# A change to a kernel

A Trainium2 kernel in raw Bass. Each change is traced through the code before it is run; then its result is given, and at the end why.

## The inputs

From the reference program:

~~~python
D_MODEL = 1024
BATCH = 1
SEQ = 512
DEPTH = 2
DEC_BATCH = 8
DEC_SEQ = 8
PAST_LEN = 256
PAGE_SIZE = 128
N_HEADS_A = 8
HEAD_DIM_A = 64
WIDTH_A = N_HEADS_A * HEAD_DIM_A
Q_BLOCK = 128
WIDTH_B = 512
N_BLOCKS_B = 8
BLOCK_B = WIDTH_B // N_BLOCKS_B
CONV_B = 4
LRU_C = 8.0
WIDTH_C = 512
CONV_C = 3
N_BRANCH = 3
FFN_HIDDEN = 2816
RMS_EPS = 1e-6
IN_SIZES = (WIDTH_A, WIDTH_A, WIDTH_A, N_HEADS_A, WIDTH_B, WIDTH_B, WIDTH_C, WIDTH_C, WIDTH_C, N_BRANCH * D_MODEL)
N_IN = 3 * WIDTH_A + N_HEADS_A + 2 * WIDTH_B + 3 * WIDTH_C + N_BRANCH * D_MODEL
N_MIX = WIDTH_A + WIDTH_B + WIDTH_C
kernel_name = 'fox_rglru_shortconv_macaron_step'
~~~

The reference program's inputs, by name, type and shape:

~~~text
x_prompt: float32 [1, 512, 1024]
x_sample: float32 [8, 8, 1024]
cache_k: float32 [20, 2, 128, 8, 64]
cache_v: float32 [20, 2, 128, 8, 64]
cache_logf: float32 [20, 2, 128, 8]
state_lru_h: float32 [8, 2, 512]
state_lru_conv: float32 [8, 2, 3, 512]
state_sc_conv: float32 [8, 2, 2, 512]
page_table: int32 [8, 2]
ffn1_norm: float32 [2, 1024]
ffn1_w_in: float32 [2, 1024, 5632]
ffn1_w_out: float32 [2, 2816, 1024]
mix_norm: float32 [2, 1024]
w_in: float32 [2, 1024, 7176]
b_forget: float32 [2, 8]
q_norm: float32 [2, 64]
k_norm: float32 [2, 64]
lru_conv_w: float32 [2, 4, 512]
lru_conv_b: float32 [2, 512]
lru_wa: float32 [2, 8, 64, 64]
lru_ba: float32 [2, 512]
lru_wx: float32 [2, 8, 64, 64]
lru_bx: float32 [2, 512]
lru_lambda: float32 [2, 512]
sc_conv_w: float32 [2, 3, 512]
w_branch: float32 [2, 1536, 1024]
w_out: float32 [2, 1024, 1024]
ffn2_norm: float32 [2, 1024]
ffn2_w_in: float32 [2, 1024, 5632]
ffn2_w_out: float32 [2, 2816, 1024]
~~~

## The kernel

This version passes the check below. Parts that the changes do not touch are left out, as marked.

~~~python
from contextlib import ExitStack
import concourse.bass as bass
import numpy as np
from concourse import mybir
F32 = mybir.dt.float32
F32R = mybir.dt.float32r
BF16 = mybir.dt.bfloat16
I32 = mybir.dt.int32
ALU = mybir.AluOpType
ACT = mybir.ActivationFunctionType
AX = mybir.AxisListType
P = 128
D = 1024
KD = D // P
DEPTH = 2
SEQ = 512
QB = SEQ // P
SB, ST = 8, 8
NS = SB * ST
N = SEQ + NS
HF = N // 2
H, HD = 8, 64
PAIRS = H // 2
WID = 512
FFN = 2816
EPS = 1e-6
PAGE = 128
NPG = 2
PAST = NPG * PAGE
N_IN = 3 * WID + H + 2 * WID + 3 * WID + 3 * D
COL_Q, COL_K, COL_V, COL_F = 0, WID, 2 * WID, 3 * WID
COL_BX = COL_F + H
COL_BY, COL_SB, COL_SC, COL_SX, COL_G = (COL_BX + WID * n for n in range(1, 6))
CONV_B, CONV_C = 4, 3
HB_, HC_ = CONV_B - 1, CONV_C - 1
STEP_B, STEP_C = HB_ + ST, HC_ + ST
UB, UC = HB_ + SEQ + SB * STEP_B, HC_ + SEQ + SB * STEP_C
XB, XCW = UB - HB_, UC - HC_
SB0, SC0 = HB_ + SEQ, HC_ + SEQ
R_CW, R_CB, R_BA, R_BX, R_LAM, R_SW, R_H0, R_CS, R_SS, NR = 0, 4, 5, 6, 7, 8, 11, 19, 43, 59
O_HP, O_CP, O_SP, O_HS, O_CS, O_SS, NO = 0, 1, 4, 6, 14, 38, 54
C_ID, C_ONE, C_BONE, C_IND, C_MREP, C_REP, C_SEL, C_M12 = 0, 128, 256, 384, 896, 960, 1088, 1104
C_KEEP = 1106
C_MD, C_MS = C_KEEP, C_KEEP + P
NCONST = C_KEEP + 2 * P
NEG = -1e30
F_W = 2 * H
class Stage:
    def __init__(self, plan, steps, units, tiles):
        assert steps == 1 or (units % 2 == 0 and tiles % 4 == 0)
        self.steps, self.units, self.tiles = steps, units, tiles
        self.first_unit, self.first_tile = plan["units"], plan["tiles"]
        plan["units"] += steps * units
        plan["tiles"] += steps * tiles
        self.plan = plan
    def slot(self, k):
        return (self.first_tile + k) % 4
    def turn(self, k, layer, step=0):
        whole = self.plan["layer_tiles"] // 4
        return layer * whole + step * (self.tiles // 4) + (self.plan["before"] + self.first_tile + k) // 4
    def unit(self, k, layer, step=0):
        return layer * self.plan["layer_units"] + step * self.units + self.first_unit + k
    def unit_slot(self, k):
        return (self.first_unit + k) % 2
AHEAD = 3
PRE_TILES = 12
# ... lines 67 to 69 left out
    def ffn(name):
        s[name + "norm"] = Stage(plan, 1, 0, 1)
        s[name] = []
        for pairs in (4, 4, 3):
            s[name].append((Stage(plan, pairs, 2, 4), Stage(plan, 2, 2, 4), 2 * pairs))
# ... lines 75 to 87 left out
def sequences(buf, first, step, at, n):
    return buf[:, first:first + SB * step].rearrange("p (s c) -> p s c", c=step)[:, :, at:at + n]
def one_each(buf, at):
    return buf[:, SB0:SB0 + SB * STEP_B].rearrange("p (s c) -> p s c", c=STEP_B)[:, :, at]
def build(nc, t_in, t_out):
    S, plan = make_plan()
    with ExitStack() as ctx:
        ctx.enter_context(nc.allow_non_contiguous_dma(reason="one value per partition: forget biases"))
        def sem(name):
            return ctx.enter_context(nc.semaphore(name))
        def sb(name, shape, dt=F32, where=ctx):
            return where.enter_context(nc.sbuf_tensor(name, shape, dt))
        ps = [ctx.enter_context(nc.psum_tensor(f"ps{i}", [P, 2, 512], F32)) for i in range(4)]
        x = sb("x", [P, KD, N])
        hh = sb("hh", [P, KD, N], F32R)
        hl = sb("hl", [P, KD, N], F32R)
        wraw = sb("wraw", [P, 2, KD * 256])
        whi = sb("whi", [P, 2, KD * P], F32R)
        wlo = sb("wlo", [P, 2, KD * P], F32R)
# ... lines 107 to 112 left out
        gain = sb("gain", [P, 26])
# ... lines 114 to 118 left out
        eps = sb("eps", [P, 2])
# ... lines 120 to 125 left out
        tmp = [sb(f"tmp{i}", [P, UB + 1]) for i in range(7)]
        ident = const[:, C_ID:C_ID + P]
        ones = const[:, C_ONE:C_ONE + P]
        bones = const[:, C_BONE:C_BONE + P]
# ... lines 130 to 143 left out
                kv = sb("kv", [P, SB * NPG, P], F32, m2)
                kpt = sb("kpt", [P, SB * PAST], F32, m2)
                prob = [sb(f"prob{i}", [P, 10 * P], F32, m2) for i in range(2)]
                probt = sb("probt", [P, 10 * P], F32, m2)
                probs = sb("probs", [P, 3 * P], F32, m2)
                probst = sb("probst", [P, 3 * P], F32, m2)
                qp = sb("qp", [P, N], F32, m2)
                kp = sb("kp", [P, N], F32, m2)
# ... lines 152 to 160 left out
                vp = sb("vp", [P, 5, P], F32, m2)
# ... lines 162 to 176 left out
        filled = [sem(f"filled{i}") for i in range(4)]
        freed = [sem(f"freed{i}") for i in range(4)]
# ... lines 179 to 189 left out
        qk_squared, qk_ready = sem("qk_squared"), sem("qk_ready")
        conv_in, xc_ready = sem("conv_in"), sem("xc_ready")
        max_ready, exp_ready, prob_ready = sem("max_ready"), sem("exp_ready"), sem("prob_ready")
        pv_done, vp_ready = sem("pv_done"), sem("vp_ready")
        gates_ready, root_in, root_ready = sem("gates_ready"), sem("root_in"), sem("root_ready")
        f_ready = sem("f_ready")
        oh_ready, o_ready = sem("oh_ready"), sem("o_ready")
        merged_ready, mh_ready, m_ready = sem("merged_ready"), sem("mh_ready"), sem("m_ready")
        y_stored = sem("y_stored")
        def wait_apart(eng, what, value):
            if not isinstance(value, int):
                value = eng.snap(value)
                eng.compute_val(value)
            eng.wait_ge(pre_done, 1)
            eng.wait_ge(what, value)
        def cols(k):
            return ps[k][:, :, 0:HF]
        def two(ap):
            return ap.rearrange("p (b n) -> p b n", b=2)
        def raw_tile(u, j, rowwise=False):
            if rowwise:
                return wraw[:, u, j * 4 * P:(j + 1) * 4 * P].rearrange("p (k c) -> p k c", c=P)
            return wraw[:, u, :].rearrange("p (k c) -> p k c", c=256)[:, :, j * P:(j + 1) * P]
        def split_tile(buf, j, rowwise=False):
            n = 4 if rowwise else KD
            return buf[:, j, 0:n * P].rearrange("p (k c) -> p k c", c=P)
        def ahead(st, k):
            k2 = k + 2
            rowwise = st is S["pair"] and k2 in (6, 7)
            return k2 // 2, k2 % 2, rowwise
        block = ctx.enter_context(nc.Block())
        @block.sync
        def _(sp):
# ... lines 223 to 243 left out
            def load(st, k, L, i, *parts):
                n = st.unit(k, L, i)
                u = st.unit_slot(k)
                sp.wait_ge(lo_ready, n * 2 - 2 + AHEAD)
                at = 0
                for name, k0, kc, c0, nc_ in parts:
                    src = t_in[name].rearrange("l (k p) n -> l p k n", p=P)[bass.ds(L, 1), :, k0:k0 + kc, bass.ds(c0, nc_)]
                    width = sum(q[4] for q in parts)
                    dst = wraw[:, u, 0:KD * width].rearrange("p (k c) -> p k c", c=width)[:, 0:kc, at:at + nc_]
                    sp.dma_start(dst, src.rearrange("l p k n -> p (l k) n")).then_inc(unit_loaded[u], 32 // len(parts))
                    at += nc_
            def ffn(name, L):
                w1, w2 = name + "_w_in", name + "_w_out"
                done = 0
                for st_in, st_out, kc in S[name]:
                    with sp.Fori(0, st_in.steps) as i:
                        load(st_in, 0, L, i, (w1, 0, KD, i * 256 + done * P, 256))
                        load(st_in, 1, L, i, (w1, 0, KD, i * 256 + (done * P + FFN), 256))
                    with sp.Fori(0, 2) as i:
                        for k in range(2):
                            load(st_out, k, L, i, (w2, done, kc, i * 512 + 256 * k, 256))
                    done += kc
            sp.wait_ge(pages_loaded, 16)
            with sp.Fori(0, DEPTH) as L:
# ... lines 268 to 277 left out
                for s in range(SB):
                    for g in range(NPG):
                        page = sp.value_load(pages[0:1, s * NPG + g:s * NPG + g + 1], min_val=0, max_val=t_in["cache_k"].shape[0] - 1)
                        src = t_in["cache_logf"][bass.ds(page, 1), bass.ds(L, 1), :, :].rearrange("a b t h -> (a b t) h")
                        sp.dma_start(lfp[:, g, s * H:(s + 1) * H], src).then_inc(lfp_loaded, 16)
                pr = S["pair"]
                with sp.Fori(0, PAIRS) as p:
                    def pages_of(name):
                        for s in range(SB):
                            for g in range(NPG):
                                page = sp.value_load(pages[0:1, s * NPG + g:s * NPG + g + 1], min_val=0, max_val=t_in["cache_k"].shape[0] - 1)
                                src = t_in[name].rearrange("a l t h d -> a l t (h d)")[bass.ds(page, 1), bass.ds(L, 1), :, bass.ds(p * P, P)]
                                sp.dma_start(kv[:, s * NPG + g, :], src.rearrange("a b t n -> (a b t) n")).then_inc(kv_loaded, 16)
                    load(pr, 0, L, p, ("w_in", 0, KD, p * P + COL_Q, P), ("w_in", 0, KD, p * P + COL_K, P))
                    load(pr, 1, L, p, ("w_in", 0, KD, p * P + COL_BX, P), ("w_in", 0, KD, p * P + COL_BY, P))
                    wait_apart(sp, filled[pr.slot(20)], pr.turn(20, L, p) - 5)
                    pages_of("cache_k")
                    load(pr, 2, L, p, ("w_in", 0, KD, p * P + COL_SC, P), ("w_in", 0, KD, p * P + COL_SX, P))
                    wait_apart(sp, filled[pr.slot(3)], pr.turn(3, L, p) + 1)
                    pages_of("cache_v")
                    load(pr, 3, L, p, ("w_in", 0, KD, p * P + COL_SB, P))
                    sp.wait_ge(filled[pr.slot(12)], pr.turn(12, L, p) + 1)
                    for j, name in enumerate(("lru_wa", "lru_wx")):
                        for e in range(2):
                            src = t_in[name][bass.ds(L, 1), bass.ds(p * 2 + e, 1), :, :].rearrange("a b i j -> (a b i) j")
                            sp.dma_start(wab[HD * e:HD * (e + 1), j, HD * e:HD * (e + 1)], src).then_inc(wab_loaded, 16)
                mg = S["merge"]
                with sp.Fori(0, mg.steps) as i:
# ... lines 306 to 328 left out
        def _(pe):
            def wait_psum(st, k, L, i=0):
                pe.wait_ge(freed[st.slot(k)], st.turn(k, L, i))
            def wait_weights(st, w, L, i=0):
                pe.wait_ge(lo_ready, st.unit(0, L, i) * 2 + (w + 1 + AHEAD))
            def project(slot, w, chunks, rhs_hi, rhs_lo, start=True, stop=True):
                for c, k in enumerate(chunks):
                    for half in range(2):
                        span = slice(half * HF, half * HF + HF)
                        out = ps[slot][:, half, 0:HF]
                        wh, wl = whi[:, w % 2, c * P:(c + 1) * P], wlo[:, w % 2, c * P:(c + 1) * P]
                        pe.matmul(out, wh, rhs_hi[:, k, span], start=(start and c == 0), stop=False)
                        pe.matmul(out, wh, rhs_lo[:, k, span], start=False, stop=False)
                        last = pe.matmul(out, wl, rhs_hi[:, k, span], start=False, stop=(stop and c == len(chunks) - 1))
                return last
            def plain(st, k, w, chunks, rhs_hi, rhs_lo, L, i=0):
                wait_weights(st, w, L, i)
                wait_psum(st, k, L, i)
                project(st.slot(k), w, chunks, rhs_hi, rhs_lo).then_inc(filled[st.slot(k)], 1)
            def norm(st, n, L):
                pe.wait_ge(sq_added, L * 24 + 8 * (n + 1))
                wait_psum(st, 0, L)
                for half in range(2):
                    last = pe.matmul(ps[st.slot(0)][:, half, 0:HF], ones, tmp[6][:, half * HF:half * HF + HF],
                                     start=True, stop=True)
                last.then_inc(filled[st.slot(0)], 1)
# ... lines 355 to 388 left out
            with pe.Fori(0, DEPTH) as L:
# ... lines 390 to 437 left out
                with pe.Fori(0, PAIRS) as p:
                    it = L * PAIRS + p
                    plain(pr, 0, 0, range(KD), hh, hl, L, p)
                    plain(pr, 1, 1, range(KD), hh, hl, L, p)
                    pe.wait_ge(kv_loaded, it * 512 + 256)
                    for k in (2, 3):
                        wait_psum(pr, k, L, p)
                        for g in range(8):
                            last = pe.transpose(ps[pr.slot(k)][:, g // 4, (g % 4) * P:(g % 4 + 1) * P], kv[:, (k - 2) * 8 + g, :], ident)
                        last.then_inc(filled[pr.slot(k)], 1)
                    for k in (4, 5):
                        pe.wait_ge(qk_squared, it * 2 + (k - 3))
                        wait_psum(pr, k, L, p)
                        for half in range(2):
                            last = pe.matmul(ps[pr.slot(k)][:, half, 0:HF], bones, tmp[k - 4][:, half * HF:half * HF + HF], start=True, stop=True)
                        last.then_inc(filled[pr.slot(k)], 1)
                    plain(pr, 6, 2, range(KD), hh, hl, L, p)
                    plain(pr, 7, 3, range(KD), hh, hl, L, p)
                    pe.wait_ge(qk_ready, it + 1)
                    for e in range(2):
                        for qb in range(QB):
# ... lines 459 to 468 left out
                            if qb % 2:
                                last.then_inc(filled[pr.slot(k)], 1)
                    wait_psum(pr, 12, L, p)
                    for k in (2, 3):
                        pe.wait_ge(freed[pr.slot(k)], pr.turn(k, L, p) + 1)
                    out = ps[pr.slot(12)][:, 0, :]
                    pe.matmul(out[:, 0:3 * P], lhss[:], rhss[:], start=True, stop=False, skip_group_check=True)
# ... lines 476 to 487 left out
                    plain(pr, 14, 5, range(KD), hh, hl, L, p)
                    pe.wait_ge(xc_ready, it + 1)
                    pe.wait_ge(wab_loaded, it * 64 + 64)
                    for k in (15, 16):
# ... lines 492 to 498 left out
                    def transposed(e, k0):
                        pe.wait_ge(prob_ready, it * 3 + (e + 1))
                        for kb in range(QB):
                            k = k0 + kb // 2
                            if kb % 2 == 0:
                                wait_psum(pr, k, L, p)
                            for qb in range(kb, QB):
                                last = pe.transpose(ps[pr.slot(k)][:, kb % 2, (qb - kb) * P:(qb - kb + 1) * P],
                                                    prob[e][:, offs[qb] + kb * P:offs[qb] + (kb + 1) * P], ident)
                            if kb % 2:
                                last.then_inc(filled[pr.slot(k)], 1)
                    def weighted(e):
                        k = 18 + 4 * e
                        pe.wait_ge(freed[pr.slot(k)], pr.turn(k, L, p) + 1)
                        for kb in range(QB):
                            last = pe.matmul(ps[pr.slot(20)][HD * e:HD * (e + 1), 0, kb * P:SEQ], vp[:, kb, HD * e:HD * (e + 1)],
                                             probt[:, koffs[kb]:koffs[kb] + (QB - kb) * P], start=(kb == 0), stop=(kb == QB - 1),
                                             skip_group_check=True)
                        if e == 0:
                            last.then_inc(pv_done, 1)
                    transposed(0, 17)
                    wait_weights(pr, 6, L, p)
                    wait_psum(pr, 19, L, p)
                    project(pr.slot(19), 6, range(4), hh, hl, stop=False)
                    wait_weights(pr, 7, L, p)
                    project(pr.slot(19), 7, range(4, KD), hh, hl, start=False).then_inc(filled[pr.slot(19)], 1)
                    pe.wait_ge(vp_ready, it + 1)
                    wait_psum(pr, 20, L, p)
                    weighted(0)
                    transposed(1, 21)
                    pe.wait_ge(prob_ready, it * 3 + 3)
                    wait_psum(pr, 23, L, p)
                    for c in range(3):
                        last = pe.transpose(ps[pr.slot(23)][:, 0, c * P:(c + 1) * P], probs[:, c * P:(c + 1) * P], ident)
                    last.then_inc(filled[pr.slot(23)], 1)
                    weighted(1)
                    pe.wait_ge(freed[pr.slot(23)], pr.turn(23, L, p) + 1)
                    pe.wait_ge(kv_loaded, it * 512 + 512)
                    out = ps[pr.slot(20)][:, 1, :]
                    pe.matmul(out[:, 0:P], vp[:, 4, :], probst[:, 2 * P:3 * P], start=True, stop=False, skip_group_check=True)
                    for s in range(SB):
                        rs = slice(16 * s, 16 * s + 16)
                        for g in range(NPG):
                            last = pe.matmul(out[:, rs], kv[:, s * NPG + g, :], probst[:, g * P + 16 * s:g * P + 16 * s + 16],
                                             start=False, stop=(s == SB - 1 and g == NPG - 1), skip_group_check=True)
                    last.then_inc(filled[pr.slot(20)], 1)
                st = S["state"]
                pe.wait_ge(f_ready, L + 1)
                wait_apart(pe, freed[st.slot(0)], st.turn(0, L))
# ... lines 548 to 578 left out
        def _(act):
            def wait_tile(st, k, L, i=0):
                act.wait_ge(filled[st.slot(k)], st.turn(k, L, i) + 1)
            def split_ahead(st, w, k, L, i=0):
                wait_tile(st, k, L, i)
                u, j, rowwise = ahead(st, w)
                base = st.first_unit + u
                slot = base % 2
                act.wait_ge(unit_loaded[slot], L * (plan["layer_units"] // 2 * 32) + i * (st.units // 2 * 32) + (base // 2 + 1) * 32)
                act.activation(split_tile(whi, j, rowwise), raw_tile(slot, j, rowwise), ACT.Copy).then_inc(hi_ready, 1)
            def norm(st, n, L):
                wait_tile(st, 0, L)
                act.activation(two(tmp[5][:, 0:N]), cols(st.slot(0)), ACT.Sqrt, bias=eps[:, 0:1]).then_inc(freed[st.slot(0)], 1)
                for c in range(KD):
                    act.wait_ge(hf_ready, L * 24 + (8 * n + c + 1))
                    act.activation(hh[:, c, :], tmp[c % 2][:, 0:N], ACT.Copy).then_inc(hh_ready, 1)
            def out_squares(st, q0, L):
                with act.Fori(0, 2) as i:
                    for k in range(4):
                        split_ahead(st, k, k, L, i)
                        if q0 is None:
                            continue
                        act.wait_ge(freed[st.slot(k)], st.turn(k, L, i) + 1)
                        act.wait_ge(sq_added, L * 24 + i * 4 + (q0 + k - 1))
                        xm = x[:, bass.ds(i * 4 + k, 1), :].rearrange("p a n -> p (a n)")
                        act.activation(tmp[2 + k % 2][:, 0:N], xm, ACT.Square).then_inc(sq_ready, 1)
            def ffn(name, n, L):
                norm(S[name + "norm"], n, L)
                for part, (st_in, st_out, kc) in enumerate(S[name]):
                    with act.Fori(0, st_in.steps) as i:
                        for k in range(4):
                            split_ahead(st_in, k, k, L, i)
                            if k < 2:
                                act.wait_ge(freed[st_in.slot(k + 2)], st_in.turn(k + 2, L, i))
                                act.activation(two(tmp[k][:, 0:N]), cols(st_in.slot(k)), ACT.Silu).then_inc(freed[st_in.slot(k)], 1)
                    out_squares(st_out, 8 * (n + 1) if part == 2 else None, L)
# ... lines 615 to 637 left out
            with act.Fori(0, DEPTH) as L:
# ... lines 639 to 660 left out
                with act.Fori(0, PAIRS) as p:
                    it = L * PAIRS + p
                    def free(k):
                        return freed[pr.slot(k)]
                    for k in (0, 1):
                        split_ahead(pr, k, k, L, p)
                        act.activation(two(tmp[k][:, 0:N]), cols(pr.slot(k)), ACT.Square).then_inc(qk_squared, 1)
                        act.activation(two((qp, kp)[k][:]), cols(pr.slot(k)), ACT.Copy).then_inc(free(k), 1)
                    for k in (2, 3):
                        wait_tile(pr, k, L, p)
                        act.activation(kpt[:, (k - 2) * 1024:(k - 1) * 1024], ps[pr.slot(k)][:, :, :].rearrange("p b n -> p (b n)"), ACT.Copy)\
                            .then_inc(free(k), 1)
                    for k in (4, 5):
                        wait_tile(pr, k, L, p)
                        act.activation(two(tmp[k - 4][:, 0:N]), cols(pr.slot(k)), ACT.Sqrt, bias=eps[:, 0:1]).then_inc(free(k), 1)
                    split_ahead(pr, 2, 6, L, p)
                    bx = ps[pr.slot(6)]
                    act.activation(tmp[2][:, HB_:HB_ + HF], bx[:, 0, 0:HF], ACT.Copy)
                    act.activation(tmp[2][:, HB_ + HF:HB_ + SEQ], bx[:, 1, 0:SEQ - HF], ACT.Copy)
                    smp = sequences(tmp[2], SB0, STEP_B, HB_, ST)
                    act.activation(smp, bx[:, 1, SEQ - HF:HF].rearrange("p (s t) -> p s t", t=ST), ACT.Copy).then_inc(free(6), 1)
                    split_ahead(pr, 3, 7, L, p)
                    gp = o[:, bass.ds(p + 4, 1), :].rearrange("p a (b n) -> p (a b) n", b=2)
                    act.activation(gp, cols(pr.slot(7)), ACT.Gelu_apprx_tanh).then_inc(free(7), 1)
                    for e in range(2):
                        act.wait_ge(max_ready, it * 3 + (e + 1))
                        for qb in range(QB):
                            k = 8 + 2 * e + qb // 2
# ... lines 689 to 692 left out
                            if qb % 2:
                                ins.then_inc(free(k), 1)
                    act.wait_ge(max_ready, it * 3 + 3)
                    act.activation(probs[:], ps[pr.slot(12)][:, 0, 0:3 * P], ACT.Exp, bias=small[:, 8:9], accum_out=small[:, 24:25])\
                        .then_inc(exp_ready, 1)
                    act.activation(kout[:, 4, :], ps[pr.slot(12)][:, 0, 3 * P:4 * P], ACT.Copy)
                    act.activation(kout[:, 0:4, :].rearrange("p b n -> p (b n)"), ps[pr.slot(12)][:, 1, :], ACT.Copy).then_inc(free(12), 1)
                    split_ahead(pr, 4, 13, L, p)
                    act.activation(two(tmp[5][:, 0:N]), cols(pr.slot(13)), ACT.Copy).then_inc(free(13), 1)
# ... lines 702 to 711 left out
                    act.activation(tmp[4][:, 0:XB], tmp[0][:, 0:XB], ACT.Square).then_inc(gates_ready, 1)
                    def copy_pt(k0):
                        for kb in range(QB):
                            k = k0 + kb // 2
                            if kb % 2 == 0:
                                wait_tile(pr, k, L, p)
                            w = (QB - kb) * P
                            off = (0, 4 * P, 7 * P, 9 * P)[kb]
                            ins = act.activation(probt[:, off:off + w], ps[pr.slot(k)][:, kb % 2, 0:w], ACT.Copy)
                            if kb == 1:
                                ins.then_inc(free(k), 1)
                        ins.then_inc(free(k0 + 1), 1)
                    copy_pt(17)
                    act.wait_ge(root_in, it + 1)
                    act.activation(tmp[5][:, 0:XB], tmp[5][:, 0:XB], ACT.Sqrt, bias=eps[:, 1:2]).then_inc(root_ready, 1)
                    split_ahead(pr, 6, 19, L, p)
                    split_ahead(pr, 7, 19, L, p)
                    act.wait_ge(pv_done, it + 1)
                    copy_pt(21)
                    wait_tile(pr, 23, L, p)
                    act.activation(probst[:], ps[pr.slot(23)][:, 0, 0:3 * P], ACT.Copy).then_inc(free(23), 1)
                    wait_tile(pr, 20, L, p)
                    op = o[:, bass.ds(p, 1), :].rearrange("p a n -> p (a n)")
                    act.activation(op[:, 0:SEQ], ps[pr.slot(20)][:, 0, :], ACT.Copy)
                    for e in range(2):
                        hs = slice(HD * e, HD * (e + 1))
                        src = ps[pr.slot(20)][hs, 1, 0:P].rearrange("p (s c) -> p s c", c=16)[:, :, ST * e:ST * (e + 1)]
                        dst = o[hs, bass.ds(p, 1), SEQ:N].rearrange("p a (s t) -> p (a s) t", t=ST)
                        ins = act.activation(dst, src, ACT.Copy)
                    ins.then_inc(free(20), 1)
                    act.wait_ge(k_stored, it * 32 + 32)
                st = S["state"]
                wait_tile(st, 0, L)
                act.wait_ge(f_ready, L + 1)
                for c in range(12):
                    act.activation(oh[:, c, :], o[:, c, :], ACT.Copy).then_inc(oh_ready, 1)
                act.activation(frow[:, :], ps[st.slot(0)][0:NO, 0, :], ACT.Copy).then_inc(freed[st.slot(0)], 1)
                mg = S["merge"]
                with act.Fori(0, mg.steps) as i:
                    for b in range(3):
                        for j in range(4):
                            k = 4 * b + j
                            split_ahead(mg, k, k, L, i)
                            if j < 2:
                                if b:
                                    act.wait_ge(freed[mg.slot(k - 2)], mg.turn(k - 2, L, i) + 1)
                                else:
                                    act.wait_ge(freed[mg.slot(k + 10)], mg.turn(k + 10, L, i) - 2)
                                act.activation(two(tmp[j][:, 0:N]), cols(mg.slot(k)), ACT.Sigmoid).then_inc(freed[mg.slot(k)], 1)
                act.wait_ge(merged_ready, L + 1)
                for c in range(KD):
# ... lines 763 to 778 left out
        def _(dve):
            def wait_tile(st, k, L, i=0):
                dve.wait_ge(filled[st.slot(k)], st.turn(k, L, i) + 1)
            def split_ahead(st, w, L, i=0):
                u, j, rowwise = ahead(st, w)
                slot = (st.first_unit + u) % 2
                dve.wait_ge(hi_ready, st.unit(0, L, i) * 2 + (w + 3))
                dve.tensor_tensor(split_tile(wlo, j, rowwise), raw_tile(slot, j, rowwise), split_tile(whi, j, rowwise).bitcast(F32),
                                  ALU.subtract).then_inc(lo_ready, 1)
# ... lines 788 to 791 left out
                def scaled(c):
                    dve.scalar_tensor_tensor(out=tmp[c % 2][:, 0:N], in0=x[:, c, :], scalar=gain[:, 8 * n + c:8 * n + c + 1],
                                             in1=tmp[4][:, 0:N], op0=ALU.mult, op1=ALU.mult).then_inc(hf_ready, 1)
# ... lines 795 to 801 left out
            def update(st, L, half):
                with dve.Fori(0, 2) as i:
                    for k in range(4):
                        split_ahead(st, k, L, i)
                        wait_tile(st, k, L, i)
                        xm = x[:, bass.ds(i * 4 + k, 1), :].rearrange("p a (b n) -> p (a b) n", b=2)
                        dve.scalar_tensor_tensor(out=xm, in0=cols(st.slot(k)), scalar=half, in1=xm, op0=ALU.mult, op1=ALU.add)\
                            .then_inc(freed[st.slot(k)], 1)
# ... lines 810 to 876 left out
            with dve.Fori(0, DEPTH) as L:
# ... lines 878 to 940 left out
                with dve.Fori(0, PAIRS) as p:
                    it = L * PAIRS + p
                    def free(k):
                        return freed[pr.slot(k)]
                    split_ahead(pr, 0, L, p)
# ... lines 946 to 952 left out
                    dve.tensor_tensor(lhss[NS:P, :].rearrange("p (a q) -> p a q", q=ST),
                                      const[NS:P, bass.ds(p * P + C_IND, P)].rearrange("p (a q) -> p a q", q=ST),
                                      cs[NS:P, PAST:PAST + ST].rearrange("p (a q) -> p a q", a=1).to_broadcast([NS, 16, ST]), ALU.mult)
                    for k, dst in ((4, qp), (5, kp)):
                        dve.wait_ge(free(k - 4), pr.turn(k - 4, L, p) + 1)
                        dve.wait_ge(free(k), pr.turn(k, L, p) + 1)
                        t = tmp[k - 4][:, 0:N]
                        dve.reciprocal(t, t)
                        dve.drain()
                        dve.scalar_tensor_tensor(out=dst[:], in0=dst[:], scalar=gain[:, 20 + k:21 + k], in1=t, op0=ALU.mult, op1=ALU.mult)
                    dve.drain()
                    for par in range(2):
                        for e in range(2):
# ... lines 966 to 968 left out
                            ins = dve.tensor_copy(dst, src)
                    ins.then_inc(qk_ready, 1)
                    def taps(out, u, n, w0, kw, bias):
                        if bias is None:
                            dve.tensor_scalar(out[:, 0:n], u[:, 0:n], prow[:, w0:w0 + 1], None, ALU.mult)
                        else:
                            dve.tensor_scalar(out[:, 0:n], u[:, 0:n], prow[:, w0:w0 + 1], prow[:, bias:bias + 1], ALU.mult, ALU.add)
                        for j in range(1, kw):
                            dve.drain()
                            ins = dve.scalar_tensor_tensor(out=out[:, 0:n], in0=u[:, j:j + n], scalar=prow[:, w0 + j:w0 + j + 1],
                                                           in1=out[:, 0:n], op0=ALU.mult, op1=ALU.add)
                        return ins
                    split_ahead(pr, 2, L, p)
                    dve.wait_ge(free(6), pr.turn(6, L, p) + 1)
                    u = tmp[2]
                    dve.memset(u[:, 0:HB_], 0.0)
                    dve.tensor_copy(sequences(u, SB0, STEP_B, 0, HB_), prow[:, R_CS:R_CS + SB * HB_].rearrange("p (s r) -> p s r", r=HB_))
# ... lines 986 to 1032 left out
                    A, I_, R_, T_, XC_ = tmp[0], tmp[1], tmp[4], tmp[5], tmp[3]
                    dve.wait_ge(gates_ready, it + 1)
                    dve.scalar_tensor_tensor(out=T_[:, 0:XB], in0=R_[:, 0:XB], scalar=1.0, in1=T_[:, 0:XB], op0=ALU.add, op1=ALU.mult)\
                        .then_inc(root_in, 1)
                    dve.tensor_tensor(I_[:, 0:XB], I_[:, 0:XB], XC_[:, 0:XB], ALU.mult)
                    dve.drain()
                    dve.wait_ge(root_ready, it + 1)
                    dve.tensor_tensor(I_[:, 0:XB], I_[:, 0:XB], T_[:, 0:XB], ALU.mult)
                    dve.tensor_tensor(small[:, 48:56], one_each(A, 0), prow[:, R_H0:R_H0 + SB], ALU.mult)
# ... lines 1042 to 1044 left out
                    dve.drain()
                    dve.tensor_tensor_scan(R_[:, 0:XB], A[:, 0:XB], I_[:, 0:XB], 0.0, ALU.mult, ALU.add)
                    dve.drain()
                    dve.wait_ge(free(7), pr.turn(7, L, p) + 1)
                    og = o[:, bass.ds(p + 4, 1), :].rearrange("p a n -> p (a n)")
                    dve.tensor_tensor(og[:, 0:SEQ], R_[:, 0:SEQ], og[:, 0:SEQ], ALU.mult)
                    ogs = o[:, bass.ds(p + 4, 1), SEQ:N].rearrange("p a (s t) -> p (a s) t", t=ST)
                    dve.tensor_tensor(ogs, sequences(R_, SB0, STEP_B, 0, ST), ogs, ALU.mult)
                    dve.tensor_copy(fcol[:, O_HP:O_HP + 1], R_[:, SEQ - 1:SEQ])
                    dve.tensor_copy(fcol[:, O_HS:O_HS + SB], one_each(R_, ST - 1))
                    split_ahead(pr, 6, L, p)
                    split_ahead(pr, 7, L, p)
                    wait_tile(pr, 19, L, p)
                    sbp = ps[pr.slot(19)]
                    oc = o[:, bass.ds(p + 8, 1), :].rearrange("p a n -> p (a n)")
                    dve.tensor_tensor(oc[:, 0:HF], uc[:, 0:HF], sbp[:, 0, 0:HF], ALU.mult)
                    dve.tensor_tensor(oc[:, HF:SEQ], uc[:, HF:SEQ], sbp[:, 1, 0:SEQ - HF], ALU.mult)
                    ocs = o[:, bass.ds(p + 8, 1), SEQ:N].rearrange("p a (s t) -> p (a s) t", t=ST)
                    dve.tensor_tensor(ocs, sequences(uc, SC0, STEP_C, 0, ST), sbp[:, 1, SEQ - HF:HF].rearrange("p (s t) -> p s t", t=ST), ALU.mult).then_inc(free(19), 1)
                    dve.drain()
                    dve.tensor_copy(fout[:, bass.ds(p, 1), :].rearrange("p a n -> p (a n)"), fcol[:])
                    dve.drain()
# ... lines 1067 to 1097 left out
            def add_squares(base):
                for m in range(KD):
                    if m == 0:
                        wait_apart(pool, sq_ready, base + (m + 1))
                        pool.tensor_copy(tmp[6][:, 0:N], tmp[2][:, 0:N]).then_inc(sq_added, 1)
                    else:
                        pool.drain()
                        pool.wait_ge(sq_ready, base + (m + 1))
                        pool.tensor_tensor(tmp[6][:, 0:N], tmp[6][:, 0:N], tmp[2 + m % 2][:, 0:N], ALU.add).then_inc(sq_added, 1)
# ... lines 1107 to 1169 left out
_OUTS = [
# ... lines 1171 to 1176 left out
def kernel(**inputs):
# ... lines 1178 to 1184 left out
    t_in = {name[3:]: nc.dram_tensor(name, a.shape, _mybir.dt.from_np(a.dtype), kind="ExternalInput").ap()
            for name, a in arrays.items()}
    t_out = {name: nc.dram_tensor(f"out_{name}", shape, _mybir.dt.float32, kind="ExternalOutput").ap()
# ... lines 1188 to 1192 left out
~~~

## The check

Each version is built for the chip and then run in the instruction-level simulator with its race detector on. The run must end, and the outputs must be finite and agree with the reference within bounds. A version can fail by a data race, a semaphore race, a deadlock, NaN or inf, wrong values, a read of memory that it has not written, or a refusal by the build. The simulator fills memory that was never written with NaN and refuses most reads of bytes that still belong to an earlier tile. The race detector takes semaphore waits and drains, with what follows from them, as order. Queue order serves between TensorE's matmuls and transposes, except in the row-tile case below; on another engine it does not order a compute instruction's write after an earlier compute instruction's read, whatever the distance. It also counts as data races, when nothing orders them, two engines on one PSUM bank and 32-partition quadrant, reads included; two matmuls from different row tiles of one tiling mode into one bank and quadrant; and two Pool instructions in which different Q7 cores both read or both write the same 16 partitions, the cores being counted from each operand's start partition. A wait on an engine's compute instruction covers its earlier compute instructions. Most reads of SBUF or PSUM bytes last written under another tensor's name are refused, padding included.

## Change 1, to the kernel above

~~~diff
--- before.py
+++ after.py
@@ -290,10 +290,10 @@
                                 sp.dma_start(kv[:, s * NPG + g, :], src.rearrange("a b t n -> (a b t) n")).then_inc(kv_loaded, 16)
                     load(pr, 0, L, p, ("w_in", 0, KD, p * P + COL_Q, P), ("w_in", 0, KD, p * P + COL_K, P))
                     load(pr, 1, L, p, ("w_in", 0, KD, p * P + COL_BX, P), ("w_in", 0, KD, p * P + COL_BY, P))
-                    wait_apart(sp, filled[pr.slot(20)], pr.turn(20, L, p) - 5)
+                    wait_apart(sp, filled[pr.slot(21)], pr.turn(21, L, p) - 5)
                     pages_of("cache_k")
                     load(pr, 2, L, p, ("w_in", 0, KD, p * P + COL_SC, P), ("w_in", 0, KD, p * P + COL_SX, P))
-                    wait_apart(sp, filled[pr.slot(3)], pr.turn(3, L, p) + 1)
+                    wait_apart(sp, filled[pr.slot(7)], pr.turn(7, L, p) + 1)
                     pages_of("cache_v")
                     load(pr, 3, L, p, ("w_in", 0, KD, p * P + COL_SB, P))
                     sp.wait_ge(filled[pr.slot(12)], pr.turn(12, L, p) + 1)
@@ -333,13 +333,11 @@
                 pe.wait_ge(lo_ready, st.unit(0, L, i) * 2 + (w + 1 + AHEAD))
             def project(slot, w, chunks, rhs_hi, rhs_lo, start=True, stop=True):
                 for c, k in enumerate(chunks):
-                    for half in range(2):
-                        span = slice(half * HF, half * HF + HF)
-                        out = ps[slot][:, half, 0:HF]
-                        wh, wl = whi[:, w % 2, c * P:(c + 1) * P], wlo[:, w % 2, c * P:(c + 1) * P]
-                        pe.matmul(out, wh, rhs_hi[:, k, span], start=(start and c == 0), stop=False)
-                        pe.matmul(out, wh, rhs_lo[:, k, span], start=False, stop=False)
-                        last = pe.matmul(out, wl, rhs_hi[:, k, span], start=False, stop=(stop and c == len(chunks) - 1))
+                    wh, wl = whi[:, w % 2, c * P:(c + 1) * P], wlo[:, w % 2, c * P:(c + 1) * P]
+                    for n, (weights, rhs) in enumerate(((wh, rhs_hi), (wh, rhs_lo), (wl, rhs_hi))):
+                        for half in range(2):
+                            last = pe.matmul(ps[slot][:, half, 0:HF], weights, rhs[:, k, half * HF:(half + 1) * HF],
+                                             start=(start and c == 0 and n == 0), stop=(stop and c == len(chunks) - 1 and n == 2))
                 return last
             def plain(st, k, w, chunks, rhs_hi, rhs_lo, L, i=0):
                 wait_weights(st, w, L, i)
@@ -439,20 +437,20 @@
                     it = L * PAIRS + p
                     plain(pr, 0, 0, range(KD), hh, hl, L, p)
                     plain(pr, 1, 1, range(KD), hh, hl, L, p)
+                    plain(pr, 2, 2, range(KD), hh, hl, L, p)
+                    for k in (3, 4):
+                        pe.wait_ge(qk_squared, it * 2 + (k - 2))
+                        wait_psum(pr, k, L, p)
+                        for half in range(2):
+                            last = pe.matmul(ps[pr.slot(k)][:, half, 0:HF], bones, tmp[k - 3][:, half * HF:half * HF + HF], start=True, stop=True)
+                        last.then_inc(filled[pr.slot(k)], 1)
+                    plain(pr, 5, 3, range(KD), hh, hl, L, p)
                     pe.wait_ge(kv_loaded, it * 512 + 256)
-                    for k in (2, 3):
+                    for k in (6, 7):
                         wait_psum(pr, k, L, p)
                         for g in range(8):
-                            last = pe.transpose(ps[pr.slot(k)][:, g // 4, (g % 4) * P:(g % 4 + 1) * P], kv[:, (k - 2) * 8 + g, :], ident)
+                            last = pe.transpose(ps[pr.slot(k)][:, g // 4, (g % 4) * P:(g % 4 + 1) * P], kv[:, (k - 6) * 8 + g, :], ident)
                         last.then_inc(filled[pr.slot(k)], 1)
-                    for k in (4, 5):
-                        pe.wait_ge(qk_squared, it * 2 + (k - 3))
-                        wait_psum(pr, k, L, p)
-                        for half in range(2):
-                            last = pe.matmul(ps[pr.slot(k)][:, half, 0:HF], bones, tmp[k - 4][:, half * HF:half * HF + HF], start=True, stop=True)
-                        last.then_inc(filled[pr.slot(k)], 1)
-                    plain(pr, 6, 2, range(KD), hh, hl, L, p)
-                    plain(pr, 7, 3, range(KD), hh, hl, L, p)
                     pe.wait_ge(qk_ready, it + 1)
                     for e in range(2):
                         for qb in range(QB):
@@ -469,7 +467,7 @@
                             if qb % 2:
                                 last.then_inc(filled[pr.slot(k)], 1)
                     wait_psum(pr, 12, L, p)
-                    for k in (2, 3):
+                    for k in (6, 7):
                         pe.wait_ge(freed[pr.slot(k)], pr.turn(k, L, p) + 1)
                     out = ps[pr.slot(12)][:, 0, :]
                     pe.matmul(out[:, 0:3 * P], lhss[:], rhss[:], start=True, stop=False, skip_group_check=True)
@@ -508,40 +506,38 @@
                             if kb % 2:
                                 last.then_inc(filled[pr.slot(k)], 1)
                     def weighted(e):
-                        k = 18 + 4 * e
+                        k = (18, 23)[e]
                         pe.wait_ge(freed[pr.slot(k)], pr.turn(k, L, p) + 1)
                         for kb in range(QB):
-                            last = pe.matmul(ps[pr.slot(20)][HD * e:HD * (e + 1), 0, kb * P:SEQ], vp[:, kb, HD * e:HD * (e + 1)],
+                            last = pe.matmul(ps[pr.slot(21)][HD * e:HD * (e + 1), 0, kb * P:SEQ], vp[:, kb, HD * e:HD * (e + 1)],
                                              probt[:, koffs[kb]:koffs[kb] + (QB - kb) * P], start=(kb == 0), stop=(kb == QB - 1),
                                              skip_group_check=True)
-                        if e == 0:
-                            last.then_inc(pv_done, 1)
+                        return last
                     transposed(0, 17)
+                    pe.wait_ge(prob_ready, it * 3 + 3)
+                    wait_psum(pr, 19, L, p)
+                    for c in range(3):
+                        last = pe.transpose(ps[pr.slot(19)][:, 0, c * P:(c + 1) * P], probs[:, c * P:(c + 1) * P], ident)
+                    last.then_inc(filled[pr.slot(19)], 1)
                     wait_weights(pr, 6, L, p)
-                    wait_psum(pr, 19, L, p)
-                    project(pr.slot(19), 6, range(4), hh, hl, stop=False)
+                    wait_psum(pr, 20, L, p)
+                    project(pr.slot(20), 6, range(4), hh, hl, stop=False)
                     wait_weights(pr, 7, L, p)
-                    project(pr.slot(19), 7, range(4, KD), hh, hl, start=False).then_inc(filled[pr.slot(19)], 1)
+                    project(pr.slot(20), 7, range(4, KD), hh, hl, start=False).then_inc(filled[pr.slot(20)], 1)
                     pe.wait_ge(vp_ready, it + 1)
-                    wait_psum(pr, 20, L, p)
-                    weighted(0)
-                    transposed(1, 21)
-                    pe.wait_ge(prob_ready, it * 3 + 3)
-                    wait_psum(pr, 23, L, p)
-                    for c in range(3):
-                        last = pe.transpose(ps[pr.slot(23)][:, 0, c * P:(c + 1) * P], probs[:, c * P:(c + 1) * P], ident)
-                    last.then_inc(filled[pr.slot(23)], 1)
-                    weighted(1)
-                    pe.wait_ge(freed[pr.slot(23)], pr.turn(23, L, p) + 1)
+                    wait_psum(pr, 21, L, p)
+                    weighted(0).then_inc(pv_done, 1)
+                    transposed(1, 22)
+                    pe.wait_ge(freed[pr.slot(19)], pr.turn(19, L, p) + 1)
                     pe.wait_ge(kv_loaded, it * 512 + 512)
-                    out = ps[pr.slot(20)][:, 1, :]
+                    out = ps[pr.slot(21)][:, 1, :]
                     pe.matmul(out[:, 0:P], vp[:, 4, :], probst[:, 2 * P:3 * P], start=True, stop=False, skip_group_check=True)
                     for s in range(SB):
                         rs = slice(16 * s, 16 * s + 16)
                         for g in range(NPG):
-                            last = pe.matmul(out[:, rs], kv[:, s * NPG + g, :], probst[:, g * P + 16 * s:g * P + 16 * s + 16],
-                                             start=False, stop=(s == SB - 1 and g == NPG - 1), skip_group_check=True)
-                    last.then_inc(filled[pr.slot(20)], 1)
+                            pe.matmul(out[:, rs], kv[:, s * NPG + g, :], probst[:, g * P + 16 * s:g * P + 16 * s + 16],
+                                      start=False, stop=(s == SB - 1 and g == NPG - 1), skip_group_check=True)
+                    weighted(1).then_inc(filled[pr.slot(21)], 1)
                 st = S["state"]
                 pe.wait_ge(f_ready, L + 1)
                 wait_apart(pe, freed[st.slot(0)], st.turn(0, L))
@@ -666,22 +662,22 @@
                         split_ahead(pr, k, k, L, p)
                         act.activation(two(tmp[k][:, 0:N]), cols(pr.slot(k)), ACT.Square).then_inc(qk_squared, 1)
                         act.activation(two((qp, kp)[k][:]), cols(pr.slot(k)), ACT.Copy).then_inc(free(k), 1)
-                    for k in (2, 3):
-                        wait_tile(pr, k, L, p)
-                        act.activation(kpt[:, (k - 2) * 1024:(k - 1) * 1024], ps[pr.slot(k)][:, :, :].rearrange("p b n -> p (b n)"), ACT.Copy)\
-                            .then_inc(free(k), 1)
-                    for k in (4, 5):
-                        wait_tile(pr, k, L, p)
-                        act.activation(two(tmp[k - 4][:, 0:N]), cols(pr.slot(k)), ACT.Sqrt, bias=eps[:, 0:1]).then_inc(free(k), 1)
-                    split_ahead(pr, 2, 6, L, p)
-                    bx = ps[pr.slot(6)]
+                    split_ahead(pr, 2, 2, L, p)
+                    bx = ps[pr.slot(2)]
                     act.activation(tmp[2][:, HB_:HB_ + HF], bx[:, 0, 0:HF], ACT.Copy)
                     act.activation(tmp[2][:, HB_ + HF:HB_ + SEQ], bx[:, 1, 0:SEQ - HF], ACT.Copy)
                     smp = sequences(tmp[2], SB0, STEP_B, HB_, ST)
-                    act.activation(smp, bx[:, 1, SEQ - HF:HF].rearrange("p (s t) -> p s t", t=ST), ACT.Copy).then_inc(free(6), 1)
-                    split_ahead(pr, 3, 7, L, p)
+                    act.activation(smp, bx[:, 1, SEQ - HF:HF].rearrange("p (s t) -> p s t", t=ST), ACT.Copy).then_inc(free(2), 1)
+                    for k in (3, 4):
+                        wait_tile(pr, k, L, p)
+                        act.activation(two(tmp[k - 3][:, 0:N]), cols(pr.slot(k)), ACT.Sqrt, bias=eps[:, 0:1]).then_inc(free(k), 1)
+                    split_ahead(pr, 3, 5, L, p)
                     gp = o[:, bass.ds(p + 4, 1), :].rearrange("p a (b n) -> p (a b) n", b=2)
-                    act.activation(gp, cols(pr.slot(7)), ACT.Gelu_apprx_tanh).then_inc(free(7), 1)
+                    act.activation(gp, cols(pr.slot(5)), ACT.Gelu_apprx_tanh).then_inc(free(5), 1)
+                    for k in (6, 7):
+                        wait_tile(pr, k, L, p)
+                        act.activation(kpt[:, (k - 6) * 1024:(k - 5) * 1024], ps[pr.slot(k)][:, :, :].rearrange("p b n -> p (b n)"), ACT.Copy)\
+                            .then_inc(free(k), 1)
                     for e in range(2):
                         act.wait_ge(max_ready, it * 3 + (e + 1))
                         for qb in range(QB):
@@ -724,21 +720,21 @@
                     copy_pt(17)
                     act.wait_ge(root_in, it + 1)
                     act.activation(tmp[5][:, 0:XB], tmp[5][:, 0:XB], ACT.Sqrt, bias=eps[:, 1:2]).then_inc(root_ready, 1)
-                    split_ahead(pr, 6, 19, L, p)
-                    split_ahead(pr, 7, 19, L, p)
+                    wait_tile(pr, 19, L, p)
+                    act.activation(probst[:], ps[pr.slot(19)][:, 0, 0:3 * P], ACT.Copy).then_inc(free(19), 1)
+                    split_ahead(pr, 6, 20, L, p)
+                    split_ahead(pr, 7, 20, L, p)
                     act.wait_ge(pv_done, it + 1)
-                    copy_pt(21)
-                    wait_tile(pr, 23, L, p)
-                    act.activation(probst[:], ps[pr.slot(23)][:, 0, 0:3 * P], ACT.Copy).then_inc(free(23), 1)
-                    wait_tile(pr, 20, L, p)
+                    copy_pt(22)
+                    wait_tile(pr, 21, L, p)
                     op = o[:, bass.ds(p, 1), :].rearrange("p a n -> p (a n)")
-                    act.activation(op[:, 0:SEQ], ps[pr.slot(20)][:, 0, :], ACT.Copy)
+                    act.activation(op[:, 0:SEQ], ps[pr.slot(21)][:, 0, :], ACT.Copy)
                     for e in range(2):
                         hs = slice(HD * e, HD * (e + 1))
-                        src = ps[pr.slot(20)][hs, 1, 0:P].rearrange("p (s c) -> p s c", c=16)[:, :, ST * e:ST * (e + 1)]
+                        src = ps[pr.slot(21)][hs, 1, 0:P].rearrange("p (s c) -> p s c", c=16)[:, :, ST * e:ST * (e + 1)]
                         dst = o[hs, bass.ds(p, 1), SEQ:N].rearrange("p a (s t) -> p (a s) t", t=ST)
                         ins = act.activation(dst, src, ACT.Copy)
-                    ins.then_inc(free(20), 1)
+                    ins.then_inc(free(21), 1)
                     act.wait_ge(k_stored, it * 32 + 32)
                 st = S["state"]
                 wait_tile(st, 0, L)
@@ -953,13 +949,13 @@
                     dve.tensor_tensor(lhss[NS:P, :].rearrange("p (a q) -> p a q", q=ST),
                                       const[NS:P, bass.ds(p * P + C_IND, P)].rearrange("p (a q) -> p a q", q=ST),
                                       cs[NS:P, PAST:PAST + ST].rearrange("p (a q) -> p a q", a=1).to_broadcast([NS, 16, ST]), ALU.mult)
-                    for k, dst in ((4, qp), (5, kp)):
-                        dve.wait_ge(free(k - 4), pr.turn(k - 4, L, p) + 1)
+                    for k, dst in ((3, qp), (4, kp)):
+                        dve.wait_ge(free(k - 3), pr.turn(k - 3, L, p) + 1)
                         dve.wait_ge(free(k), pr.turn(k, L, p) + 1)
-                        t = tmp[k - 4][:, 0:N]
+                        t = tmp[k - 3][:, 0:N]
                         dve.reciprocal(t, t)
                         dve.drain()
-                        dve.scalar_tensor_tensor(out=dst[:], in0=dst[:], scalar=gain[:, 20 + k:21 + k], in1=t, op0=ALU.mult, op1=ALU.mult)
+                        dve.scalar_tensor_tensor(out=dst[:], in0=dst[:], scalar=gain[:, 21 + k:22 + k], in1=t, op0=ALU.mult, op1=ALU.mult)
                     dve.drain()
                     for par in range(2):
                         for e in range(2):
@@ -979,7 +975,7 @@
                                                            in1=out[:, 0:n], op0=ALU.mult, op1=ALU.add)
                         return ins
                     split_ahead(pr, 2, L, p)
-                    dve.wait_ge(free(6), pr.turn(6, L, p) + 1)
+                    dve.wait_ge(free(2), pr.turn(2, L, p) + 1)
                     u = tmp[2]
                     dve.memset(u[:, 0:HB_], 0.0)
                     dve.tensor_copy(sequences(u, SB0, STEP_B, 0, HB_), prow[:, R_CS:R_CS + SB * HB_].rearrange("p (s r) -> p s r", r=HB_))
@@ -1045,7 +1041,7 @@
                     dve.drain()
                     dve.tensor_tensor_scan(R_[:, 0:XB], A[:, 0:XB], I_[:, 0:XB], 0.0, ALU.mult, ALU.add)
                     dve.drain()
-                    dve.wait_ge(free(7), pr.turn(7, L, p) + 1)
+                    dve.wait_ge(free(5), pr.turn(5, L, p) + 1)
                     og = o[:, bass.ds(p + 4, 1), :].rearrange("p a n -> p (a n)")
                     dve.tensor_tensor(og[:, 0:SEQ], R_[:, 0:SEQ], og[:, 0:SEQ], ALU.mult)
                     ogs = o[:, bass.ds(p + 4, 1), SEQ:N].rearrange("p a (s t) -> p (a s) t", t=ST)
@@ -1054,13 +1050,13 @@
                     dve.tensor_copy(fcol[:, O_HS:O_HS + SB], one_each(R_, ST - 1))
                     split_ahead(pr, 6, L, p)
                     split_ahead(pr, 7, L, p)
-                    wait_tile(pr, 19, L, p)
-                    sbp = ps[pr.slot(19)]
+                    wait_tile(pr, 20, L, p)
+                    sbp = ps[pr.slot(20)]
                     oc = o[:, bass.ds(p + 8, 1), :].rearrange("p a n -> p (a n)")
                     dve.tensor_tensor(oc[:, 0:HF], uc[:, 0:HF], sbp[:, 0, 0:HF], ALU.mult)
                     dve.tensor_tensor(oc[:, HF:SEQ], uc[:, HF:SEQ], sbp[:, 1, 0:SEQ - HF], ALU.mult)
                     ocs = o[:, bass.ds(p + 8, 1), SEQ:N].rearrange("p a (s t) -> p (a s) t", t=ST)
-                    dve.tensor_tensor(ocs, sequences(uc, SC0, STEP_C, 0, ST), sbp[:, 1, SEQ - HF:HF].rearrange("p (s t) -> p s t", t=ST), ALU.mult).then_inc(free(19), 1)
+                    dve.tensor_tensor(ocs, sequences(uc, SC0, STEP_C, 0, ST), sbp[:, 1, SEQ - HF:HF].rearrange("p (s t) -> p s t", t=ST), ALU.mult).then_inc(free(20), 1)
                     dve.drain()
                     dve.tensor_copy(fout[:, bass.ds(p, 1), :].rearrange("p a n -> p (a n)"), fcol[:])
                     dve.drain()
~~~

### Trace

1. Hunks in order.
 - SP: the cache_k load waits on tile 21 instead of 20, and the cache_v load on tile 7 instead of 3.
 - `project`: the loop nest becomes chunk, product, half.
 - PE head: tile 2 = BX, 3 and 4 = q/k norms, 5 = BY, 6 and 7 = cached-K transposes.
 - PE: the tile 12 wait moves to `freed` of 6 and 7.
 - PE tail: 19 = probs transposes, 20 = SB projection, 21 = PV, 22 and 23 = second probability transposes; `weighted(1)` goes last.
 - ACT head and tail: the same renumbering and order.
 - DVE: norm tiles 3 and 4, gain column `21 + k`, `free(2)`, `free(5)`, tile 20 for SB.

2. `project`. For c=0, n=0, each half gets start, and halves 0 and 1 of `ps[slot]` are separate 2 KiB banks (`[P, 2, 512]` F32). The Trainium skill's PSUM page says a `first_mm` clears only its own bank in the written quadrants, so half 1's start leaves half 0 alone. For c=0, n=1,2 both halves accumulate. Stop falls on n=2 of the last chunk. The split SB call has `start=False` for chunks 4..7 and accumulates. `last` is the final half-1 matmul, issued last; the Trainium skill's TensorE page says matmuls complete in program order, so `filled` covers both halves. Sound.

3. Are all 24 tiles filled and freed once? Fills: 0,1,2 by `plain`, 3 and 4 bones, 5 `plain`, 6 and 7 transposes, 19 probs, 20 SB, 21 by `weighted(1)`, 22 and 23 by `transposed(1, 22)`. Frees: ACT for 0..7, 19 and 21; DVE for 20; `copy_pt(22)` frees 22 at kb=1 and 23 at kb=3. Middle tiles are untouched, though some of their lines are left out. The step is still 24/4 = 6 turns. Slot sharing: 2/6, 3/7, 19/23, and 20 with next 0. Each later fill has `wait_psum`, so increments on one slot are ordered.

4. Head, first trip (it=0). PE fills 0,1; ACT squares and copies, giving `qk_squared` 1, 2. PE tile 2 needs split tile 2, made by DVE `split_ahead(pr, 0)`. Tiles 3,4 wait `it * 2 + (k - 2)` = 1, 2: right. Tile 4 needs free(0), tile 5 free(1), 6 free(2), 7 free(3), all from ACT, which takes tiles in the order 0..7 as PE does. No cycle there.

5. Weight buffers. ACT `split_ahead(pr, 2, 2)` overwrites `whi[0]` after tile 2, the last user of w=2; `split_ahead(pr, 3, 5)` overwrites `whi[1]` after tile 5, the user of w=3. DVE writes `wlo` after `hi_ready`, which follows the same fill. For w=6,7 both wait tile 20, whose fill ends both projections. Closed.

6. Can SP now deadlock? Unit 2 is loaded after the wait on the previous trip's filled 21, before the wait on filled 7. ACT at tiles 2 and 5 needs unit 2 for w=4,5. That load needs `lo_ready` of unit 0, split in the preceding trip. Tile 7 needs only units 0,1 and cache_k. Unit 3 is loaded after filled 7 and first needed at ACT tile 13. No circle.

7. `kv`. cache_k for p+1 waits `turn(21) - 5`, the previous tile 21 plus one since a trip is 6 turns; `weighted(1)` raises it after the cached-V matmuls. On p=0 this resolves to the tile three before the pair, later on PE than the old one. cache_v overwrites after filled 7, raised by the last K transpose. `kv_loaded` 256 and 512 still separate the two loads.

8. Norm operands. DVE k=3 waits free(0) and free(3), k=4 free(1) and free(4), with `tmp[0]`, `tmp[1]`. Gain columns are 24 and 25, as before. ACT's Sqrt overwrites `tmp[k - 3]` after the fill that ends PE's read. Legal and ordered.

9. ACT now writes `tmp[2]` earlier. Does it meet the preceding trip's DVE reads? Old ACT learned of the end of DVE's SB reads through tile 23, whose slot DVE had freed. Now DVE frees 20, and next tile 0 waits that slot; ACT passes `split_ahead(pr, 0, 0)` on filled 0 before writing anything of the trip. So every DVE access up to `.then_inc(free(20), 1)`, `uc` included wherever it lies, precedes. After p=3 the state tile has the same slot and waits it. Closed.

10. `o[p + 4]` is written at tile 5 and DVE waits `free(5)`; conv input waits `free(2)`. `kpt` is complete at free(6), free(7), and tile 12 waits both. Its next write follows a later fill, so tile 12's reads are over.

11. Tail. `probst`: ACT writes after filled 19; PE waits `turn(19) + 1` before the sample matmuls. The next write follows filled 21, which ACT awaited. `probt`: weighted(0) waits free 18; `copy_pt(22)` waits `pv_done`; weighted(1) waits `turn(23) + 1`; the next `copy_pt(17)` follows filled 21. `probs` is transposed before filled 19, so the next Exp is ordered too.

12. PSUM tile 21. weighted(0) uses bank 0 partitions 0..63, the samples bank 1, weighted(1) bank 0 partitions 64..127. Its start clears quadrants 2 and 3 only, leaving head 0 intact. All contractions use 128 rows, so no different row tiles. ACT reads only after filled 21.

13. Tail deadlock? ACT order is 17, 18, `root_in`, 19, 20, `pv_done`, 22, 23, 21. PE order is 17, 18, 19, 20, weighted(0), 22, 23, samples, weighted(1). Tile 23 needs free(19), issued before ACT's tile 20 wait. DVE reaches `root_in` without tile 19 or 20, then waits hi_ready 6,7, raised after filled 20. No cycle on printed lines.

14. The moved `prob_ready, it * 3 + 3` now precedes the SB projection. A cycle would need its third increment behind DVE's `wait_tile(pr, 20, L, p)`. The increment's lines are left out. Likewise the lines that write `vp` and their wait are left out; weighted(1) and samples still end before filled 21. Neither is settled by printed code.

15. Weighing: every printed hazard has a wait. The riskiest new access is ACT's early `tmp[2]` write in the next trip, closed by tile 0's `wait_psum` on the slot DVE frees as 20. The remaining doubt is the hidden place of `prob_ready` and any hidden reference to old tile numbers. The forecast is a pass.

Verdict before the run: it passes the check (chance of passing: 80 in 100).

### Result

The version failed with a data race.

~~~text
RaceCondition: Single-core race (core 0)
READ(o) without proper synchronization with prior op WRITE(o) which is Activation instruction #357, but this READ is only synchronized with Activation instructions through #356.
Prior Instruction I-6913 : ACT Activation out=[dt.float32@o_set:R[Activation_tmp_6911][[6912, 128], [1, 512]]] in=[dt.float32@ps3_set:[[1024, 128], [1, 512]], 0, 1, 0] func=ActivationFunctionType.Copy 
Current Instruction I-6942 : ACT Activation out=[dt.float32r@oh_set+1728:[[6912, 128], [1, 576]]] in=[dt.float32@o_set+1728:[[6912, 128], [1, 576]], 0, 1, 0] func=ActivationFunctionType.Copy  update:S[oh_ready]++1
~~~

## Trying a fix

The read is ACT's state copy for `c` = 3 (offset 1728 = 3 * 576). The unordered write, ACT #357, is the last trip's `op[:, 0:SEQ]` copy from tile 21; #356 is the last copy of `copy_pt(22)`, which `weighted(1)` awaits through free 23. Before the change, ACT freed tile 20, which shares its slot with the state tile, so PE's state wait covered all of ACT's output copies. Now DVE frees 20, and nothing before the `oh` copies waits for ACT's `free(21)`. In earlier trips the next tile 1 waits that slot; trip 3 has only the later merge tile 0. Step 9 checked only DVE's side. The repair must supply that completion, for the two per-head copies too. ACT, the only reader at fault, can wait itself without delaying PE's state matmul.

~~~diff
--- before.py
+++ after.py
@@ -740,4 +740,5 @@
                 wait_tile(st, 0, L)
                 act.wait_ge(f_ready, L + 1)
+                act.wait_ge(freed[pr.slot(21)], pr.turn(21, L, PAIRS - 1) + 1)
                 for c in range(12):
                     act.activation(oh[:, c, :], o[:, c, :], ACT.Copy).then_inc(oh_ready, 1)
~~~

`turn(21, L, PAIRS - 1) + 1` is reached only by the last trip's `free(21)`, attached to the final output copy, so all three writes of `o` precede the `oh` copies. ACT issued that increment earlier, so no deadlock arises. The slot's next increment, for merge tile 0, comes after this wait, so it makes no semaphore race. The left-out lines may hide another dependence on the old tile 20 order; a pass remains more likely. Chance of passing: 82 in 100.

The patched version passed the check.

The pass confirms that the wait closes this race and uncovers no second fault in the check; the patched version was not run on a chip. It cures the fault and keeps the renumbering. Copies of `o` chunks other than 3 now wait too. A wait on the same slot before PE's state matmul would also serve. That the state and merge tiles follow the pair tiles rests on left-out plan lines, so the forecast's slot count is likely.

## Why change 1 failed

The check's rule decides: waits and drains, with what follows from them, are order, and ACT's place in its own queue is not. Before the change PE's `wait_apart(pe, freed[st.slot(0)], st.turn(0, L))` carried that order back to ACT through `wait_tile(st, 0, L)`; afterwards the same wait counts DVE's increment. On a chip the outcome is unclear (not run): the Trainium skill's VectorE page reports stale same-engine reads, but other copies and waits intervene here.

The trace in hindsight. Step 9 is true for DVE's accesses but stopped short: "After p=3 the state tile has the same slot and waits it. Closed." It used DVE's free of that slot only for `tmp[2]` and `uc`, and did not ask whose increment had stood there before.

Of `o`, step 10 examined `o[p + 4]` only, and steps 11 and 12 followed `probst`, `probt`, `probs` and the PSUM tile, never the SBUF destination `op`. No step visited `act.activation(oh[:, c, :], o[:, c, :], ACT.Copy)`, printed just past the end of the hunk with the renumbered `free(21)`. Following the p=3 trip past the loop's end would have shown the gap that the patched version fills with its wait on tile 21's slot.

Step 15's "every printed hazard has a wait" is false for this pair. Step 6's "Tile 7 needs only units 0,1 and cache_k" is false too: tile 6 waits for `free(2)`, which ACT gives only after `split_ahead(pr, 2, 2, L, p)` has waited for unit 2. It makes no circle, since SP issues the load of unit 2 before its wait on filled 7. The counts in steps 3, 7 and 8 recount correctly.

To carry over. When ring tiles are renumbered, check for each moved `then_inc` which later wait on that slot also ordered the engine's other accesses, and follow the last trip into the code after the loop. A slot freed by another engine carries the first engine's writes only where that engine had waited for them, directly or through other waits, before its increment.
